# A change to a kernel

A Trainium2 kernel in Tile for eight cores. Each change is traced through the code before it is run; then its result is given, and at the end why.

## The reference

~~~python
import math
import jax, jax.numpy as jnp
from jax import lax
import numpy as np
D_MODEL = 1024
BATCH = 1
SEQ = 256
DEPTH = 2
CHUNK = 64
N_PREV_CHUNKS = 8
BAND = CHUNK * (N_PREV_CHUNKS + 1)
MAX_REL = 128
HEAD_DIM = 64
MIX_WIDTH = D_MODEL
D_SB = MIX_WIDTH // 2
D_CA = MIX_WIDTH - D_SB
H_SB = D_SB // HEAD_DIM
H_CA = D_CA // HEAD_DIM
SB_QBLOCK = 128
D_FF = int(round(8 * D_MODEL / 3 / 256)) * 256
FFN_RESIDUAL = 0.5
ALPHA = (2 * DEPTH) ** 0.25
BETA_INIT = (8 * DEPTH) ** -0.25
LN_EPS = 1e-5
RMS_EPS = 1e-6
kernel_name = "hybrid_stickbreak_chunkattn_macaron_deepnorm"
def layer_norm(x, g, b):
    xf = x.astype(jnp.float32)
    mu = jnp.mean(xf, axis=-1, keepdims=True)
    xc = xf - mu
    var = jnp.mean(xc * xc, axis=-1, keepdims=True)
    y = xc * lax.rsqrt(var + LN_EPS) * g.astype(jnp.float32) + b.astype(jnp.float32)
    return y.astype(x.dtype)
def swiglu(x, w_gate, w_up, w_down):
    return (jax.nn.silu(x @ w_gate) * (x @ w_up)) @ w_down
def head_rmsnorm(o, g):
    of = o.astype(jnp.float32)
    of = of * lax.rsqrt(jnp.mean(of * of, axis=-1, keepdims=True) + RMS_EPS)
    b, s, h, d = o.shape
    return (of.reshape(b, s, h * d) * g.astype(jnp.float32)).astype(o.dtype)
def stick_breaking_attention(q, k, v):
    seq = q.shape[2]
    scale = 1.0 / math.sqrt(q.shape[-1])
    outs = []
    for i in range(seq // SB_QBLOCK):
        q0 = i * SB_QBLOCK
        q1 = q0 + SB_QBLOCK
        qi = q[:, :, q0:q1]
        kp = k[:, :, :q1]
        vp = v[:, :, :q1]
        z = jnp.einsum('bhqd,bhkd->bhqk', qi, kp).astype(jnp.float32) * scale
        t_pos = q0 + jnp.arange(SB_QBLOCK)[:, None]
        s_pos = jnp.arange(q1)[None, :]
        causal = s_pos < t_pos
        log_keep = jnp.where(causal, jax.nn.log_sigmoid(-z), 0.0)
        log_surv = lax.cumsum(log_keep, axis=3, reverse=True) - log_keep
        w = jnp.where(causal, jnp.exp(jax.nn.log_sigmoid(z) + log_surv), 0.0)
        outs.append(jnp.einsum('bhqk,bhkd->bhqd', w.astype(v.dtype), vp))
    return jnp.concatenate(outs, axis=2)
def chunked_rel_attention(q, k, v, rel_bias):
    b, seq, h, d = q.shape
    n_chunks = seq // CHUNK
    pad = N_PREV_CHUNKS * CHUNK
    scale = 1.0 / math.sqrt(d)
    k_pad = jnp.pad(k, ((0, 0), (pad, 0), (0, 0), (0, 0)))
    v_pad = jnp.pad(v, ((0, 0), (pad, 0), (0, 0), (0, 0)))
    qi = jnp.arange(CHUNK)[:, None]
    kj = jnp.arange(BAND)[None, :]
    rel = qi + pad - kj
    bias = rel_bias[:, jnp.clip(rel, -MAX_REL, MAX_REL) + MAX_REL].astype(jnp.float32)
    neg = jnp.finfo(jnp.float32).min
    def one_chunk(c):
        start = c * CHUNK
        qc = lax.dynamic_slice_in_dim(q, start, CHUNK, axis=1)
        kc = lax.dynamic_slice_in_dim(k_pad, start, BAND, axis=1)
        vc = lax.dynamic_slice_in_dim(v_pad, start, BAND, axis=1)
        sc = jnp.einsum('bqhd,bkhd->bhqk', qc, kc).astype(jnp.float32) * scale + bias
        valid = (start - pad + jnp.arange(BAND)) >= 0
        sc = jnp.where(valid[None, None, None, :], sc, neg)
        p = jax.nn.softmax(sc, axis=-1).astype(v.dtype)
        return jnp.einsum('bhqk,bkhd->bqhd', p, vc)
    out = lax.map(one_chunk, jnp.arange(n_chunks))
    return jnp.moveaxis(out, 0, 1).reshape(b, seq, h, d)
def setup_float32(seed: int = 0) -> dict:
    key = jax.random.key(0)
    ks = jax.random.split(key, 32)
    f32 = jnp.float32
    L, D, F = DEPTH, D_MODEL, D_FF
    std_d = D ** -0.5
    std_f = F ** -0.5
    def nrm(k, shape, std):
        return jax.random.normal(k, shape, f32) * std
    def gain(k, shape):
        return 1.0 + 0.02 * jax.random.normal(k, shape, f32)
    x = jax.random.normal(ks[0], (BATCH, SEQ, D), f32)
    w_in = jnp.concatenate([
        nrm(ks[1], (L, D, D_SB), std_d),
        nrm(ks[2], (L, D, D_SB), std_d),
        nrm(ks[3], (L, D, D_SB), std_d * BETA_INIT),
        nrm(ks[4], (L, D, D_CA), std_d),
        nrm(ks[5], (L, D, D_CA), std_d),
        nrm(ks[6], (L, D, D_CA), std_d * BETA_INIT),
    ], axis=-1)
    return {
        "x": x,
        "ffn1_w_gate": nrm(ks[7], (L, D, F), std_d),
        "ffn1_w_up": nrm(ks[8], (L, D, F), std_d),
        "ffn1_w_down": nrm(ks[9], (L, F, D), std_f * BETA_INIT),
        "ln1_g": gain(ks[10], (L, D)),
        "ln1_b": 0.02 * jax.random.normal(ks[11], (L, D), f32),
        "w_in": w_in,
        "rel_bias": 0.1 * jax.random.normal(ks[12], (L, H_CA, 2 * MAX_REL + 1), f32),
        "sb_out_g": gain(ks[13], (L, D_SB)),
        "ca_out_g": gain(ks[14], (L, D_CA)),
        "w_out": nrm(ks[15], (L, MIX_WIDTH, D), MIX_WIDTH ** -0.5 * BETA_INIT),
        "ln2_g": gain(ks[16], (L, D)),
        "ln2_b": 0.02 * jax.random.normal(ks[17], (L, D), f32),
        "ffn2_w_gate": nrm(ks[18], (L, D, F), std_d),
        "ffn2_w_up": nrm(ks[19], (L, D, F), std_d),
        "ffn2_w_down": nrm(ks[20], (L, F, D), std_f * BETA_INIT),
        "ln3_g": gain(ks[21], (L, D)),
        "ln3_b": 0.02 * jax.random.normal(ks[22], (L, D), f32),
    }
def reference_float32(x, ffn1_w_gate, ffn1_w_up, ffn1_w_down, ln1_g, ln1_b, w_in, rel_bias,
              sb_out_g, ca_out_g, w_out, ln2_g, ln2_b, ffn2_w_gate, ffn2_w_up,
              ffn2_w_down, ln3_g, ln3_b):
    b, seq, _ = x.shape
    cuts = [D_SB, 2 * D_SB, 3 * D_SB, 3 * D_SB + D_CA, 3 * D_SB + 2 * D_CA]
    for l in range(DEPTH):
        x = layer_norm(ALPHA * x + FFN_RESIDUAL * swiglu(x, ffn1_w_gate[l], ffn1_w_up[l], ffn1_w_down[l]),
                       ln1_g[l], ln1_b[l])
        h = x @ w_in[l]
        qa, ka, va, qb, kb, vb = jnp.split(h, cuts, axis=-1)
        to_bhsd = lambda t, nh: t.reshape(b, seq, nh, HEAD_DIM).transpose(0, 2, 1, 3)
        oa = stick_breaking_attention(to_bhsd(qa, H_SB), to_bhsd(ka, H_SB), to_bhsd(va, H_SB))
        oa = oa.transpose(0, 2, 1, 3)
        to_bshd = lambda t, nh: t.reshape(b, seq, nh, HEAD_DIM)
        ob = chunked_rel_attention(to_bshd(qb, H_CA), to_bshd(kb, H_CA), to_bshd(vb, H_CA), rel_bias[l])
        mixed = jnp.concatenate([head_rmsnorm(oa, sb_out_g[l]), head_rmsnorm(ob, ca_out_g[l])], axis=-1)
        x = layer_norm(ALPHA * x + mixed @ w_out[l], ln2_g[l], ln2_b[l])
        x = layer_norm(ALPHA * x + FFN_RESIDUAL * swiglu(x, ffn2_w_gate[l], ffn2_w_up[l], ffn2_w_down[l]),
                       ln3_g[l], ln3_b[l])
    return x
_drawn_inputs = setup_float32
def setup_float32(seed=0):
    import zlib
    import numpy as np
    out = dict(_drawn_inputs(seed))
    spreads = {}
    factors = {}
    for name, (base, spread) in spreads.items():
        noise = np.random.default_rng([zlib.crc32(name.encode()), seed]).standard_normal(out[name].shape)
        drawn = base * np.exp(spread * noise) if base else spread * noise
        out[name] = __import__('jax').numpy.asarray(drawn.astype(out[name].dtype))
    for name, factor in factors.items():
        out[name] = (out[name] * factor).astype(out[name].dtype)
    return out
def setup_inputs():
    return {k: jnp.asarray(v).astype(jnp.bfloat16) for k, v in setup_float32(0).items()}
def reference(**inputs):
    out = reference_float32(**{k: v.astype(jnp.float32) for k, v in inputs.items()})
    return jax.tree.map(lambda v: v.astype(jnp.bfloat16), out)
~~~

## The kernel

This version passes the check below. Lines that stand in the diff are not repeated here, as marked.

~~~python
import ml_dtypes
import numpy as np
from concourse import bass, mybir
ALL = ("core_a", "core_b", "hbm")
# ... lines 5 to 11 stand in the diff
        spec[f + "_w_gate"] = (None, None, ALL)
        spec[f + "_w_up"] = (None, None, ALL)
        spec[f + "_w_down"] = (None, ALL, None)
    return spec
def kernel(tc, ins, outs):
    nc = tc.nc
# ... lines 18 to 101 stand in the diff
            t = cp.tile([128, n], bf, name=name)
            nc.gpsimd.memset(t[:], val)
            nc.gpsimd.affine_select(out=t[:], in_=t[:], pattern=pattern, compare_op=op, fill=fill, base=base, channel_multiplier=mult)
            return t
        def full(name, val, dt=bf, n=128):
            t = cp.tile([128, n], dt, name=name)
# ... lines 108 to 145 stand in the diff
                nc.tensor.transpose(tp[:, c, :], xo[:, c * 128:(c + 1) * 128], ident[0:32, 0:32])
# ... lines 147 to 155 stand in the diff
        agi = [[[cp.tile([128, 4, 16], bf, name=f"agi{s}{h}{j}") for j in range(2)] for h in range(2)] for s in range(NX - 1)]
        ago = [[[cp.tile([128, 8, 4, 16], bf, name=f"ago{s}{h}{j}") for j in range(2)] for h in range(2)] for s in range(NX - 1)]
        fin = [cp.tile([16, D], bf, name=f"fin{h}") for h in range(2)]
        fino = [cp.tile([128, D], bf, name=f"fino{h}") for h in range(2)]
# ... lines 160 to 173 stand in the diff
                    rcv[s][h][j][:].rearrange("p r c t -> p r (c t)"), src[s][h][j][:].rearrange("p r c t -> p r (c t)"),
                    remote_sem=sem, rearrange="R p S f -> S p R f")
                cc.wait_inc(sem, inc, acquire=[rcv[s][h][j][:]])
            def ag(s, h, j):
                sem = cc.sems[s * 8 + h * 4 + 2 + j]
                inc = cc.remote_dma_broadcast_einops(
# ... lines 180 to 276 stand in the diff
                for kb in range(nb):
                    nc.tensor.matmul(z[:, kb, :], ntri[:], sp[:, kb, :], start=False, stop=True, skip_group_check=True)
                    if kb < h:
# ... lines 280 to 317 stand in the diff
                for j in range(2):
                    for k, a_ in enumerate(alphas):
                        nc.tensor.matmul(P[:, 4 * j:4 * j + 4, :], a_[:], xown[h][j][:], start=(j == 0 and k == 0), stop=False, skip_group_check=True)
                for j in range(2):
                    for r in range(8):
                        nc.tensor.matmul(P[:, 4 * j:4 * j + 4, :], scale_id[:], rcv[s][h][j][:, r, :, :], start=False, stop=(r == 7), skip_group_check=True)
                yb = wk.tile([128, 8, 2, 16], bf, tag="yb", name="yb")
                nc.scalar.activation(yb[:, :, 1, :], P[:], ACT.Square)
                nc.vector.tensor_copy(yb[:, :, 0, :], P[:])
                yield
                st = ps.tile([128, 2, 16], f32, tag="sm", bufs=2, name="st")
                for c in range(8):
                    nc.tensor.matmul(st[:], mean1[:], yb[:, c, :, :], start=(c == 0), stop=(c == 7))
                m2 = wk.tile([128, 16], f32, tag="m2", name="m2")
# ... lines 332 to 356 stand in the diff
                            nc.tensor.transpose(ft[:, c, :], yo[:, 4 * j + c, :], ident[:])
                        o = fin[h][:, j * 512:(j + 1) * 512]
                        if j:
                            nc.scalar.copy(o, ft[:].rearrange("p c d -> p (c d)"))
                        else:
                            nc.vector.tensor_copy(o, ft[:].rearrange("p c d -> p (c d)"))
# ... lines 363 to 401 stand in the diff
~~~

## The check

Each version is built for the chip and then run in the instruction-level simulator with its race detector on. The run must end, and the outputs must be finite and agree with the reference within bounds. A version can fail by a data race, a semaphore race, a deadlock, NaN or inf, wrong values, a read of memory that it has not written, or a refusal by the build. The simulator fills memory that was never written with NaN and refuses most reads of bytes that still belong to an earlier tile. Tile gives a tile its slot at its first write; tiles of one tag take their slots in the order in which the code first writes them, while other ready work may be reordered; a deadlock over slots is found when the kernel is built.

## Change 1, to the kernel above

~~~diff
--- before.py
+++ after.py
@@ -5,7 +5,6 @@
 L, D, S, F, FF = 2, 1024, 256, 2816, 352
 ALPHA = (2 * L) ** 0.25
 NEG = -30000.0
-WARM = 8
 def input_shard_spec():
     spec = {"rel_bias": (None, ALL, None), "sb_out_g": (None, ALL), "ca_out_g": (None, ALL)}
     for f in ("ffn1", "ffn2"):
@@ -18,84 +17,97 @@
     bf, f32 = mybir.dt.bfloat16, mybir.dt.float32
     ACT, ALU = mybir.ActivationFunctionType, mybir.AluOpType
     AX = mybir.AxisListType
-    pid = nc.sync.partition_id()
-    pida = nc.scalar.partition_id()
+    ET = mybir.EngineType
     with (
+        tc.manual_schedule(engines={ET.PE, ET.Activation, ET.DVE, ET.SP}),
         tc.sbuf_pool(name="const", bufs=1) as cp,
         tc.sbuf_pool(name="work", bufs=2) as wk,
         tc.psum_pool(name="ps", bufs=1) as ps,
         tc.tile_pool(name="dr", bufs=1, space=bass.MemoryType.DRAM) as dr,
     ):
         nc.scalar.preload_act_table_set("natural_log_exp_and_others")
-        xr = cp.tile([128, 2, D], bf, name="xr")
-        nc.sync.dma_start(out=xr[:, 0, :], in_=ins["x"][0, 0:128, :])
-        ffw = {}
+        wm = cp.tile([128, 128], bf, name="wm")
+        nc.vector.memset(wm[:], 0.0)
+        def warm(n):
+            wt = ps.tile([128, 4, 128], f32, tag="gu", bufs=4, name="wt")
+            for _ in range(n):
+                nc.tensor.matmul(wt[:, 0, :], wm[:], wm[:], start=True, stop=True)
         paced = []
         def ld(out, in_, now=False):
             if now:
                 nc.sync.dma_start(out=out, in_=in_)
             else:
                 paced.append((out, in_))
-        def pace(ins, n):
+        def pace(after, n):
             for _ in range(min(n, len(paced))):
                 d = nc.sync.dma_start(out=paced[0][0], in_=paced[0][1])
                 paced.pop(0)
-                if ins is not None:
-                    tc.add_manual_dep(d.ins, ins.ins.name, mybir.DependencyInfo(mybir.DependencyClass.Sync, mybir.DependencyReason.DATA), reason="pace")
+                if after is not None:
+                    tc.add_manual_dep(d.ins, after.ins.name, mybir.DependencyInfo(mybir.DependencyClass.Sync, mybir.DependencyReason.DATA), reason="pace")
+        ffw, atw = {}, {}
         def load_ffn(l, f, now=False):
             g = cp.tile([128, 8, FF], bf, name=f"wg{l}{f}")
             u = cp.tile([128, 8, FF], bf, name=f"wu{l}{f}")
             d = cp.tile([128, 3, D], bf, name=f"wd{l}{f}")
-            gv = ins[f"ffn{f}_w_gate"][l].rearrange("(c p) f -> p c f", p=128)
-            uv = ins[f"ffn{f}_w_up"][l].rearrange("(c p) f -> p c f", p=128)
-            dv = ins[f"ffn{f}_w_down"][l]
-            for w, v in ((g, gv), (u, uv)):
+            for w, n in ((g, "gate"), (u, "up")):
+                v = ins[f"ffn{f}_w_{n}"][l].rearrange("(c p) f -> p c f", p=128)
                 for i in range(0, 8, 4):
                     ld(w[:, i:i + 4, :], v[:, i:i + 4, :], now)
-                if now and w is g:
-                    ld(xr[:, 1, :], ins["x"][0, 128:256, :], now)
+            dv = ins[f"ffn{f}_w_down"][l]
             for k in range(2):
                 ld(d[:, k, :], dv[k * 128:(k + 1) * 128], now)
             ld(d[0:96, 2, :], dv[256:352], now)
             ffw[l, f] = (g, u, d)
-        atw = {}
-        def load_att(l):
+        def load_att(l, now=False):
             wi = cp.tile([128, 8, 6, 64], bf, name=f"wi{l}")
             wv = ins["w_in"][l].rearrange("(c p) (g f) -> p c g f", p=128, g=6)
             for dst, g in enumerate((0, 3, 1, 4, 2, 5)):
-                ld(wi[:, :, dst, :], wv[:, :, g, bass.ds(pid * 64, 64)])
+                ld(wi[:, :, dst, :], wv[:, :, g, bass.ds(pid * 64, 64)], now)
             wo = cp.tile([128, D], bf, name=f"wo{l}")
-            ld(wo[0:64, :], ins["w_out"][l, bass.ds(pid * 64, 64), :])
-            ld(wo[64:128, :], ins["w_out"][l, bass.ds(pid * 64 + 512, 64), :])
+            ld(wo[0:64, :], ins["w_out"][l, bass.ds(pid * 64, 64), :], now)
+            ld(wo[64:128, :], ins["w_out"][l, bass.ds(pid * 64 + 512, 64), :], now)
             atw[l] = (wi, wo)
+        xr = cp.tile([128, 2, D], bf, name="xr")
+        nc.sync.dma_start(out=xr[:, 0, :], in_=ins["x"][0, 0:128, :])
         load_ffn(0, 1, True)
+        nc.sync.dma_start(out=xr[:, 1, :], in_=ins["x"][0, 128:256, :])
+        pid = nc.sync.partition_id()
         xo = cp.tile([32, D], bf, name="xo")
         for h in range(2):
-            nc.scalar.dma_start(out=xo[h * 16:(h + 1) * 16, :], in_=ins["x"][0, bass.ds(pida * 16 + h * 128, 16), :])
-        vec = cp.tile([100, 128], bf, name="vec")
+            nc.sync.dma_start(out=xo[h * 16:(h + 1) * 16, :], in_=ins["x"][0, bass.ds(pid * 16 + h * 128, 16), :])
+        vec1 = cp.tile([32, 128], bf, name="vec1")
+        vec2 = cp.tile([68, 128], bf, name="vec2")
         names = [f"ln{i}_{gb}" for i in (1, 2, 3) for gb in "gb"]
         for i, n in enumerate(names):
-            nc.scalar.dma_start(out=vec[i * 16:(i + 1) * 16, :], in_=ins[n].rearrange("l (c p) -> (l c) p", p=128))
-        nc.scalar.dma_start(out=vec[96:98, 0:64], in_=ins["sb_out_g"][:, :])
-        nc.scalar.dma_start(out=vec[96:98, 64:128], in_=ins["ca_out_g"][:, :])
+            v, o = (vec1, i * 16) if i < 2 else (vec2, (i - 2) * 16)
+            ld(v[o:o + 16, :], ins[n].rearrange("l (c p) -> (l c) p", p=128), i < 2)
+        sm_loads = list(paced)
+        paced.clear()
+        sm_loads.append((vec2[64:66, 0:64], ins["sb_out_g"][:, :]))
+        sm_loads.append((vec2[64:66, 64:128], ins["ca_out_g"][:, :]))
         tb = {}
         for l in range(L):
             rb = ins["rel_bias"]
             scr = dr.tile([1, 256], bf, name=f"scr{l}")
-            nc.scalar.dma_start(out=scr[0:1, 0:128], in_=rb[l, 0:1, 129:257])
             last = rb[l, 0:1, 256:257]
-            nc.scalar.dma_start(out=scr[0:1, 128:256].rearrange("a (b c) -> (a b) c", c=1),
-                              in_=bass.AP(tensor=last.tensor, offset=last.offset, ap=[[0, 128], [1, 1]]))
             t0 = cp.tile([128, 128], bf, name=f"t0{l}")
             t1 = cp.tile([128, 128], bf, name=f"t1{l}")
             r0 = rb[l, 0:1, 1:256]
-            nc.scalar.dma_start(out=t0[:], in_=bass.AP(tensor=r0.tensor, offset=r0.offset, ap=[[1, 128], [1, 128]]))
             s0 = scr[0:1, :]
-            nc.scalar.dma_start(out=t1[:], in_=bass.AP(tensor=s0.tensor, offset=s0.offset, ap=[[1, 128], [1, 128]]))
+            sm_loads += [
+                (scr[0:1, 0:128], rb[l, 0:1, 129:257]),
+                (scr[0:1, 128:256].rearrange("a (b c) -> (a b) c", c=1), bass.AP(tensor=last.tensor, offset=last.offset, ap=[[0, 128], [1, 1]])),
+                (t0[:], bass.AP(tensor=r0.tensor, offset=r0.offset, ap=[[1, 128], [1, 128]])),
+                (t1[:], bass.AP(tensor=s0.tensor, offset=s0.offset, ap=[[1, 128], [1, 128]])),
+            ]
             tb[l] = (t0, t1)
         load_att(0)
+        wo0 = [paced.pop(), paced.pop()]
+        paced += sm_loads[4:9] + wo0 + [sm_loads[9]] + sm_loads[0:2]
         load_ffn(0, 2)
+        paced += sm_loads[2:4]
         load_ffn(1, 1)
+        paced += sm_loads[10:]
         load_att(1)
         load_ffn(1, 2)
         def tri(name, val, fill, pattern, base, mult, op, n=128):
@@ -108,38 +120,39 @@
             nc.gpsimd.memset(t[:], val)
             return t
         ident = tri("ident", 1.0, 0.0, [[-1, 128]], 0, 1, ALU.is_equal)
+        one = full("one", 1.0, f32, 1)
         half = tri("half", 0.5, 0.0, [[-1, 128]], 0, 1, ALU.is_equal)
+        a_hi = float(np.float32(ALPHA).astype(ml_dtypes.bfloat16))
+        alphas = [tri(f"alpha{i}", v, 0.0, [[-1, 128]], 0, 1, ALU.is_equal) for i, v in enumerate((a_hi, ALPHA - a_hi))]
+        mean1 = full("mean1", 1.0 / D)
         flip = tri("flip", 1.0, 0.0, [[1, 128]], -127, 1, ALU.is_equal)
         ntri = tri("ntri", -1.0, 0.0, [[-1, 128]], 0, 1, ALU.is_ge)
         strict = tri("strict", 0.0, NEG, [[1, 128]], 0, -1, ALU.is_gt)
-        a_hi = float(np.float32(ALPHA).astype(ml_dtypes.bfloat16))
-        alphas = [tri(f"alpha{i}", v, 0.0, [[-1, 128]], 0, 1, ALU.is_equal) for i, v in enumerate((a_hi, ALPHA - a_hi))]
         nones = full("nones", -1.0)
-        mean1 = full("mean1", 1.0 / D)
         bd = full("bd", 0.0)
         nc.gpsimd.memset(bd[0:64, 0:64], 1.0 / 64)
         nc.gpsimd.memset(bd[64:128, 64:128], 1.0 / 64)
-        e5 = full("e5", 1e-5, f32, 1)
         e6 = full("e6", 1e-6, f32, 1)
-        one = full("one", 1.0, f32, 1)
         qlo = full("qlo", 1.0)
         nc.gpsimd.memset(qlo[:, 64:128], 0.0)
         khi = full("khi", NEG)
         nc.gpsimd.memset(khi[:, 0:64], 0.0)
         xT = [[cp.tile([128, 8, 4, 16], bf, name=f"xT{h}{j}") for j in range(2)] for h in range(2)]
         def transpose_x(h):
-            for c in range(8):
-                tp = ps.tile([128, 128], bf, tag="gu", bufs=4, name="tp")
-                nc.tensor.transpose(tp[:], xr[:, h, c * 128:(c + 1) * 128], ident[:])
-                o = xT[h][c // 4][:, :, c % 4, :]
-                i = tp[:].rearrange("p (r t) -> p r t", t=16)
-                if c % 2:
+            for j in range(2):
+                tp = ps.tile([128, 4, 128], bf, tag="gu", bufs=4, name="tp")
+                for c in range(4):
+                    nc.tensor.transpose(tp[:, c, :], xr[:, h, (4 * j + c) * 128:(4 * j + c + 1) * 128], ident[:])
+                o = xT[h][j][:].rearrange("p r c t -> p c r t")
+                i = tp[:].rearrange("p c (r t) -> p c r t", t=16)
+                if j:
                     nc.scalar.copy(o, i)
                 else:
                     nc.vector.tensor_copy(o, i)
         x0 = [[cp.tile([128, 4, 16], bf, name=f"x0{h}{j}") for j in range(2)] for h in range(2)]
         xown = [x0[0], x0[1]]
-        vt = cp.tile([128, 98], f32, name="vt")
+        vt1 = cp.tile([128, 32], f32, name="vt1")
+        vt2 = cp.tile([128, 66], f32, name="vt2")
         def transpose_small():
             tp = ps.tile([128, 8, 32], bf, tag="sm", bufs=2, name="tpo")
             for c in range(8):
@@ -147,9 +160,13 @@
             for h in range(2):
                 for j in range(2):
                     nc.vector.tensor_copy(x0[h][j][:], tp[:, 4 * j:4 * j + 4, h * 16:(h + 1) * 16])
-            tp = ps.tile([128, 98], bf, tag="sm", bufs=2, name="tpv")
-            nc.tensor.transpose(tp[:], vec[0:98, :], ident[0:98, 0:98])
-            nc.vector.tensor_copy(vt[:], tp[:])
+            tp = ps.tile([128, 32], bf, tag="sm", bufs=2, name="tpv")
+            nc.tensor.transpose(tp[:], vec1[:], ident[0:32, 0:32])
+            nc.vector.tensor_copy(vt1[:], tp[:])
+        def transpose_vec2():
+            tp = ps.tile([128, 66], bf, tag="sm", bufs=2, name="tpw")
+            nc.tensor.transpose(tp[:], vec2[0:66, :], ident[0:66, 0:66])
+            nc.vector.tensor_copy(vt2[:], tp[:])
         NX = 6
         src = [[[cp.tile([128, 8, 4, 16], bf, name=f"src{s}{h}{j}") for j in range(2)] for h in range(2)] for s in range(NX)]
         rcv = [[[cp.tile([128, 8, 4, 16], bf, name=f"rcv{s}{h}{j}") for j in range(2)] for h in range(2)] for s in range(NX)]
@@ -160,14 +177,7 @@
         louts = [t[:] for s in rcv + ago for h in s for t in h] + [t[:] for t in fino]
         Ks = [cp.tile([128, 2, 128], bf, name=f"K{l}") for l in range(L)]
         Vs = [cp.tile([128, 2, 128], bf, name=f"V{l}") for l in range(L)]
-        def evac(acc, j, s, h):
-            o = src[s][h][j][:].rearrange("p s c t -> p c s t")
-            a = acc[:].rearrange("p c (s t) -> p c s t", t=16)
-            if j:
-                nc.vector.tensor_copy(o, a)
-            else:
-                nc.scalar.copy(o, a)
-        with tc.collective(replica_groups=[list(range(8))], shared_outs=louts, sems=8 * NX) as cc, tc.manual_schedule(engines={mybir.EngineType.PE}):
+        with tc.collective(replica_groups=[list(range(8))], shared_outs=louts, sems=8 * NX) as cc:
             def a2a(s, h, j):
                 sem = cc.sems[s * 8 + h * 4 + j]
                 inc = cc.remote_dma_broadcast_einops(
@@ -180,97 +190,112 @@
                     ago[s][h][j][:].rearrange("p r c t -> p r (c t)"), agi[s][h][j][:].rearrange("p c t -> p (c t)"),
                     remote_sem=sem, repeat="R p f -> S p R f")
                 cc.wait_inc(sem, inc, acquire=[ago[s][h][j][:]])
-            def warm(n):
-                wt = ps.tile([128, 128], f32, tag="gu", bufs=4, name="wt")
-                for _ in range(n):
-                    nc.tensor.matmul(wt[:], nones[:], mean1[:], start=True, stop=True)
-            def proj(specs, xs):
-                for j in range(2):
-                    for p, w in specs:
+            def evac(acc, j, s, h):
+                o = src[s][h][j][:].rearrange("p s c t -> p c s t")
+                a = acc[:].rearrange("p c (s t) -> p c s t", t=16)
+                if j:
+                    nc.vector.tensor_copy(o, a)
+                else:
+                    nc.scalar.copy(o, a)
+                a2a(s, h, j)
+            def proj(p, ws, xs):
+                for j in range(2):
+                    for m, w in enumerate(ws):
                         for c in range(4 * j, 4 * j + 4):
-                            mm = nc.tensor.matmul(p, w(c), xs[j][:, :, c % 4, :], start=(c == 0), stop=(c == 7))
+                            mm = nc.tensor.matmul(p(m), w(c), xs[j][:, :, c % 4, :], start=(c == 0 and m == 0), stop=(c == 7), skip_group_check=True)
                 return mm
-            def ffn(s, h, l, f):
+            def ffn(s, h, l, f, step, paced_after):
                 g, u, d = ffw[l, f]
                 xs = xT[h]
-                hT = wk.tile([128, 3, 128], bf, tag="hT", name="hT")
-                sg = []
                 ms = [(0, 128), (128, 128), (256, 96)]
-                def silu(pg, n):
-                    gc = wk.tile([128, 128], f32, tag="gc", bufs=3, name="gc")
-                    nc.vector.tensor_scalar(out=gc[0:n], in0=pg[0:n], scalar1=-40.0, scalar2=None, op0=ALU.max)
-                    e = wk.tile([128, 128], f32, tag="e", bufs=3, name="e")
-                    nc.scalar.activation(e[0:n], gc[0:n], ACT.Exp, scale=-1.0)
-                    nc.scalar.activation(e[0:n], e[0:n], ACT.Ln, bias=one[0:n])
-                    nc.scalar.activation(e[0:n], e[0:n], ACT.Exp, scale=-1.0)
-                    q = wk.tile([128, 128], f32, tag="sg", bufs=3, name="sg")
-                    nc.vector.tensor_tensor(out=q[0:n], in0=gc[0:n], in1=e[0:n], op=ALU.mult)
-                    sg.append(q)
-                pgs = [ps.tile([128, 128], f32, tag="gu", bufs=4, name=f"pg{m}") for m in range(3)]
-                for grp in ((0, 1), (2,)):
-                    mm = proj([(pgs[m][0:ms[m][1], :], lambda c, m=m: g[:, c, ms[m][0]:sum(ms[m])]) for m in grp], xs)
-                    for m in grp:
-                        silu(pgs[m], ms[m][1])
-                    yield mm
-                for m, (o, n) in enumerate(ms):
-                    pu = ps.tile([128, 128], f32, tag="gu", bufs=4, name="pu")
-                    mm = proj([(pu[0:n, :], lambda c: u[:, c, o:o + n])], xs)
-                    nc.vector.tensor_tensor(out=hT[0:n, m, :], in0=sg[m][0:n], in1=pu[0:n], op=ALU.mult)
-                    yield mm
+                hT = [wk.tile([128, 128], bf, tag=f"hT{m}", name=f"hT{m}") for m in range(3)]
+                pg = ps.tile([128, 2, 128], f32, tag="gu", bufs=4, name="pg")
+                gc = wk.tile([128, 2, 128], f32, tag="gc", name="gc")
+                e = wk.tile([128, 2, 128], f32, tag="e", name="e")
+                pg2 = ps.tile([128, 128], f32, tag="gu", bufs=4, name="pg2")
+                gc2 = wk.tile([128, 128], f32, tag="gc2", name="gc2")
+                e2 = wk.tile([128, 128], f32, tag="e2", name="e2")
+                pus = []
+                def up(m):
+                    o, n = ms[m]
+                    pu = ps.tile([128, 128], f32, tag="gu", bufs=4, name=f"pu{m}")
+                    proj(lambda _: pu[0:n, :], [lambda c: u[:, c, o:o + n]], xs)
+                    pus.append(pu)
+                def hmul(m, q):
+                    n = ms[m][1]
+                    nc.vector.tensor_tensor(out=hT[m][0:n], in0=q, in1=pus[m][0:n], op=ALU.mult)
+                mm = proj(lambda m: pg[:, m, :], [lambda c: g[:, c, 0:128], lambda c: g[:, c, 128:256]], xs)
+                paced_after(mm)
+                nc.vector.tensor_scalar(out=gc[:], in0=pg[:], scalar1=-40.0, scalar2=None, op0=ALU.max)
+                nc.scalar.activation(e[:], gc[:], ACT.Exp, scale=-1.0)
+                step()
+                nc.scalar.activation(e[:], e[:], ACT.Ln, bias=one[:])
+                proj(lambda m: pg2[0:96, :], [lambda c: g[:, c, 256:352]], xs)
+                nc.vector.tensor_scalar(out=gc2[0:96], in0=pg2[0:96], scalar1=-40.0, scalar2=None, op0=ALU.max)
+                step()
+                nc.scalar.activation(e[:], e[:], ACT.Exp, scale=-1.0)
+                up(0)
+                nc.scalar.activation(e2[0:96], gc2[0:96], ACT.Exp, scale=-1.0)
+                step()
+                nc.vector.tensor_tensor(out=gc[:], in0=gc[:], in1=e[:], op=ALU.mult)
+                nc.scalar.activation(e2[0:96], e2[0:96], ACT.Ln, bias=one[0:96])
+                nc.scalar.activation(e2[0:96], e2[0:96], ACT.Exp, scale=-1.0)
+                up(1)
+                hmul(0, gc[:, 0, :])
+                step()
+                hmul(1, gc[:, 1, :])
+                up(2)
+                nc.vector.tensor_tensor(out=gc2[0:96], in0=gc2[0:96], in1=e2[0:96], op=ALU.mult)
+                hmul(2, gc2[0:96])
                 accs = [ps.tile([128, 4, 128], f32, tag="acc", bufs=2, name=f"acc{j}") for j in range(2)]
-                for m0 in ((0, 1), (2,)):
+                for m in range(3):
                     for j in range(2):
+                        n = ms[m][1]
                         for c in range(4):
-                            for m in m0:
-                                n = ms[m][1]
-                                cc_ = (4 * j + c) * 128
-                                nc.tensor.matmul(accs[j][:, c, :], d[0:n, m, cc_:cc_ + 128], hT[0:n, m, :],
-                                                 start=(m == 0 and c == 0), stop=(m == 2), skip_group_check=True)
-                        if m0 == (2,):
+                            cc_ = (4 * j + c) * 128
+                            nc.tensor.matmul(accs[j][:, c, :], d[0:n, m, cc_:cc_ + 128], hT[m][0:n],
+                                             start=(m == 0 and c == 0), stop=(m == 2), skip_group_check=True)
+                        if m == 2:
                             evac(accs[j], j, s, h)
-                            late.append((s, h, j))
-                        yield None
-            def att(s, h, l):
+            def att(s, h, l, step, paced_after):
                 wi, wo = atw[l]
                 xs = xT[h]
                 K, V = Ks[l], Vs[l]
                 nb = h + 1
-                pq = ps.tile([128, 128], f32, tag="gu", bufs=4, name="pq")
-                pk = ps.tile([128, 128], f32, tag="gu", bufs=4, name="pk")
+                xc = wk.tile([128, 8, 128], bf, tag="xc", name="xc")
+                for j in range(2):
+                    nc.vector.tensor_copy(xc[:, 4 * j:4 * j + 4, :].rearrange("p c (r t) -> p c r t", t=16), xs[j][:].rearrange("p r c t -> p c r t"))
+                pqk = ps.tile([128, 2, 128], f32, tag="gu", bufs=4, name="pqk")
                 pv = ps.tile([128, 128], f32, tag="gu", bufs=4, name="pv")
-                proj([(pq[:], lambda c: wi[:, c, 0:2, :]), (pk[:], lambda c: wi[:, c, 2:4, :])], xs)
-                xc = wk.tile([128, 8, 128], bf, tag="xc", name="xc")
-                for j in range(2):
-                    nc.vector.tensor_copy(xc[:, 4 * j:4 * j + 4, :].rearrange("p c (r t) -> p c r t", t=16), xs[j][:].rearrange("p r c t -> p c r t"))
+                mm = proj(lambda m: pqk[:, m, :], [lambda c: wi[:, c, 0:2, :], lambda c: wi[:, c, 2:4, :]], xs)
                 Q = wk.tile([128, 128], bf, tag="Q", name="Q")
-                nc.scalar.activation(Q[:], pq[:], ACT.Copy, scale=0.125)
-                nc.vector.tensor_copy(K[:, h, :], pk[:])
-                yield None
+                nc.scalar.activation(Q[:], pqk[:, 0, :], ACT.Copy, scale=0.125)
+                nc.vector.tensor_copy(K[:, h, :], pqk[:, 1, :])
                 for c in range(8):
                     mm = nc.tensor.matmul(pv[:], xc[:, c, :], wi[:, c, 4:6, :], start=(c == 0), stop=(c == 7))
-                nc.vector.tensor_copy(V[:, h, :], pv[:])
-                yield mm
+                paced_after(mm)
                 z = ps.tile([128, 2, 128], f32, tag="gu", bufs=4, name="z")
-                for kb in range(nb):
-                    nc.tensor.matmul(z[:, kb, :], K[0:64, kb, :], Q[0:64, :], start=(kb == 0), stop=(kb < h), skip_group_check=True)
-                nc.tensor.matmul(z[:, h, :], ident[:], strict[:], start=False, stop=True, skip_group_check=True)
+                nc.tensor.matmul(z[:, h, :], ident[:], strict[:], start=True, stop=False, skip_group_check=True)
+                for kb in range(nb):
+                    nc.tensor.matmul(z[:, kb, :], K[0:64, kb, :], Q[0:64, :], start=False, stop=True, skip_group_check=True)
                 sc = ps.tile([128, 2, 128], f32, tag="gu", bufs=4, name="sc")
-                for kb in range(nb):
-                    nc.tensor.matmul(sc[:, kb, :], Q[64:128, :], K[64:128, kb, :], start=(kb == 0), stop=False, skip_group_check=True)
-                    nc.tensor.matmul(sc[:, kb, :], tb[l][h - kb][:], flip[:], start=False, stop=(kb < h), skip_group_check=True)
-                nc.tensor.matmul(sc[:, h, :], qlo[0:1, :], khi[0:1, :], start=False, stop=True, skip_group_check=True)
-                yield None
+                nc.tensor.matmul(sc[:, h, :], qlo[0:1, :], khi[0:1, :], start=True, stop=False, skip_group_check=True)
+                for kb in range(nb):
+                    nc.tensor.matmul(sc[:, kb, :], tb[l][h - kb][:], flip[:], start=False, stop=False, skip_group_check=True)
+                    nc.tensor.matmul(sc[:, kb, :], Q[64:128, :], K[64:128, kb, :], start=False, stop=True, skip_group_check=True)
                 ab = wk.tile([128, 2, 128], f32, tag="ab", name="ab")
                 nc.scalar.activation(ab[:, 0:nb], z[:, 0:nb], ACT.Abs)
+                nc.vector.tensor_copy(V[:, h, :], pv[:])
                 nc.scalar.activation(ab[:, 0:nb], ab[:, 0:nb], ACT.Exp, scale=-1.0)
-                nc.scalar.activation(ab[:, 0:nb], ab[:, 0:nb], ACT.Ln, bias=one[:])
-                sp = wk.tile([128, 2, 128], bf, tag="sp", name="sp")
-                nc.vector.scalar_tensor_tensor(out=sp[:, 0:nb], in0=z[:, 0:nb], scalar=0.0, in1=ab[:, 0:nb], op0=ALU.max, op1=ALU.add)
                 nm = wk.tile([128, 1], f32, tag="nm", name="nm")
                 nc.vector.tensor_reduce(out=nm[:], in_=sc[:, 0:nb], axis=AX.XY, op=ALU.max, negate=True)
+                nc.scalar.activation(ab[:, 0:nb], ab[:, 0:nb], ACT.Ln, bias=one[:])
                 p = wk.tile([128, 2, 128], bf, tag="p", name="p")
                 sm = wk.tile([128, 1], f32, tag="sm", name="sm")
                 nc.scalar.activation(p[:, 0:nb], sc[:, 0:nb], ACT.Exp, bias=nm[:], accum_out=sm[:])
+                step()
+                sp = wk.tile([128, 2, 128], bf, tag="sp", name="sp")
+                nc.vector.scalar_tensor_tensor(out=sp[:, 0:nb], in0=z[:, 0:nb], scalar=0.0, in1=ab[:, 0:nb], op0=ALU.max, op1=ALU.add)
                 nc.vector.reciprocal(out=sm[:], in_=sm[:])
                 dg = wk.tile([128, 128], bf, tag="dg", name="dg")
                 nc.vector.tensor_scalar(out=dg[:], in0=ident[:], scalar1=sm[:], scalar2=None, op0=ALU.mult)
@@ -280,38 +305,41 @@
                         nc.tensor.matmul(z[:, kb, :], nones[:], sp[:, h, :], start=False, stop=True, skip_group_check=True)
                 w = wk.tile([128, 2, 128], bf, tag="w", name="w")
                 nc.scalar.activation(w[:, 0:nb], z[:, 0:nb], ACT.Exp)
+                step()
                 pT = ps.tile([128, 2, 128], f32, tag="gu", bufs=4, name="pT")
                 for kb in range(nb):
                     nc.tensor.matmul(pT[:, kb, :], p[:, kb, :], dg[:], start=True, stop=True)
                 pTs = wk.tile([128, 2, 128], bf, tag="pTs", name="pTs")
                 nc.vector.tensor_copy(pTs[:, 0:nb], pT[:, 0:nb])
-                yield None
-                o = ps.tile([128, 128], f32, tag="sm", bufs=2, name="o")
+                step()
+                warm(6)
+                o_ = ps.tile([128, 4, 128], f32, tag="acc", bufs=2, name="o")
+                o = o_[:, 0, :]
+                for kb in range(nb):
+                    nc.tensor.matmul(o[0:64, :], V[:, kb, 0:64], w[:, kb, :], start=(kb == 0), stop=(kb == h), skip_group_check=True)
                 for kb in range(nb):
                     nc.tensor.matmul(o[64:128, :], V[:, kb, 64:128], pTs[:, kb, :], start=(kb == 0), stop=(kb == h), skip_group_check=True)
-                for kb in range(nb):
-                    nc.tensor.matmul(o[0:64, :], V[:, kb, 0:64], w[:, kb, :], start=(kb == 0), stop=(kb == h), skip_group_check=True)
-                yield None
                 sq = wk.tile([128, 128], bf, tag="sq", name="sq")
-                nc.scalar.activation(sq[:], o[:], ACT.Square)
-                ms = ps.tile([128, 128], f32, tag="sm", bufs=2, name="ms")
-                nc.tensor.matmul(ms[:], bd[:], sq[:], start=True, stop=True)
-                yield None
+                nc.scalar.activation(sq[:], o, ACT.Square)
+                step()
+                ms_ = ps.tile([128, 4, 128], f32, tag="acc", bufs=2, name="ms")
+                ms = ms_[:, 0, :]
+                nc.tensor.matmul(ms, bd[:], sq[:], start=True, stop=True)
+                warm(8)
                 rs = wk.tile([128, 128], f32, tag="rs", name="rs")
-                nc.scalar.activation(rs[:], ms[:], ACT.Ln, bias=e6[:])
+                nc.scalar.activation(rs[:], ms, ACT.Ln, bias=e6[:])
                 nc.scalar.activation(rs[:], rs[:], ACT.Exp, scale=-0.5)
                 mx = wk.tile([128, 128], bf, tag="mx", name="mx")
-                nc.vector.scalar_tensor_tensor(out=mx[:], in0=o[:], scalar=vt[:, 96 + l:97 + l], in1=rs[:], op0=ALU.mult, op1=ALU.mult)
+                nc.vector.scalar_tensor_tensor(out=mx[:], in0=o, scalar=vt2[:, 64 + l:65 + l], in1=rs[:], op0=ALU.mult, op1=ALU.mult)
                 for j in range(2):
                     acc = ps.tile([128, 4, 128], f32, tag="acc", bufs=2, name=f"acc{j}")
                     for c in range(4):
                         cc_ = (4 * j + c) * 128
                         nc.tensor.matmul(acc[:, c, :], wo[:, cc_:cc_ + 128], mx[:], start=True, stop=True, skip_group_check=True)
                     evac(acc, j, s, h)
-                    late.append((s, h, j))
-                    yield None
+                warm(8)
             def ln(s, h, l, i, scale_id):
-                gcol = (i - 1) * 32 + l * 8
+                vt, gcol = (vt1, l * 8) if i == 1 else (vt2, (i - 2) * 32 + l * 8)
                 gv = vt[:, gcol:gcol + 8].unsqueeze(2).to_broadcast([128, 8, 16])
                 bv = vt[:, gcol + 16:gcol + 24].unsqueeze(2).to_broadcast([128, 8, 16])
                 P = ps.tile([128, 8, 16], f32, tag="sm", bufs=2, name="P")
@@ -332,25 +360,29 @@
                 nc.scalar.activation(m2[:], st[:, 0, :], ACT.Square)
                 mu = wk.tile([128, 16], f32, tag="mu", name="mu")
                 nc.vector.tensor_copy(mu[:], st[:, 0, :])
+                yield
                 nc.vector.scalar_tensor_tensor(out=m2[:], in0=st[:, 1, :], scalar=1e-5, in1=m2[:], op0=ALU.add, op1=ALU.subtract)
                 nc.scalar.activation(m2[:], m2[:], ACT.Ln)
                 nc.scalar.activation(m2[:], m2[:], ACT.Exp, scale=-0.5)
                 y = wk.tile([128, 8, 16], f32, tag="y", name="y")
                 nc.vector.tensor_tensor(out=y[:], in0=P[:], in1=mu[:].unsqueeze(1).to_broadcast([128, 8, 16]), op=ALU.subtract)
                 nc.vector.tensor_tensor(out=y[:], in0=y[:], in1=gv, op=ALU.mult)
+                yield
+                last = s == NX - 1
+                yo = wk.tile([128, 8, 16], bf, tag="yo", name="yo") if last else None
                 rb_ = m2[:].unsqueeze(1).to_broadcast([128, 4, 16])
-                if s < NX - 1:
-                    for j in range(2):
-                        yj = y[:, 4 * j:4 * j + 4, :]
-                        nc.vector.tensor_tensor(out=yj, in0=yj, in1=rb_, op=ALU.mult)
-                        nc.vector.tensor_tensor(out=agi[s][h][j][:], in0=yj, in1=bv[:, 4 * j:4 * j + 4, :], op=ALU.add)
+                yj = [y[:, 4 * j:4 * j + 4, :] for j in range(2)]
+                for j in range(2):
+                    nc.vector.tensor_tensor(out=yj[j], in0=yj[j], in1=rb_, op=ALU.mult)
+                for j in range(2):
+                    o = yo[:, 4 * j:4 * j + 4, :] if last else agi[s][h][j][:]
+                    nc.vector.tensor_tensor(out=o, in0=yj[j], in1=bv[:, 4 * j:4 * j + 4, :], op=ALU.add)
+                    if not last:
                         ag(s, h, j)
+                if not last:
                     xown[h] = agi[s][h]
                     xT[h] = ago[s][h]
                 else:
-                    yo = wk.tile([128, 8, 16], bf, tag="yo", name="yo")
-                    nc.vector.tensor_tensor(out=y[:], in0=y[:], in1=m2[:].unsqueeze(1).to_broadcast([128, 8, 16]), op=ALU.mult)
-                    nc.vector.tensor_tensor(out=yo[:], in0=y[:], in1=bv, op=ALU.add)
                     for j in range(2):
                         ft = ps.tile([16, 4, 128], bf, tag="gu", bufs=4, name="ft")
                         for c in range(4):
@@ -363,39 +395,33 @@
                     sem = cc.sems[s * 8 + h * 4 + 2]
                     inc = cc.remote_dma_broadcast_einops(fino[h][:], fin[h][:], remote_sem=sem, repeat="R t f -> S (R t) f")
                     cc.wait_inc(sem, inc, acquire=[fino[h][:]])
-                    nc.sync.dma_start(out=outs[0][0, h * 128:(h + 1) * 128, :], in_=fino[h][:])
-            late = []
-            quota = {0: 8, 1: 2, 2: 3, 3: 3, 4: 3, 5: 4, 6: 4, 7: 4, 8: 3, 9: 4}
+                    stores.append((outs[0][0, h * 128:(h + 1) * 128, :], fino[h][:]))
+            stores = []
+            quota = {0: 3, 1: 8, 2: 7, 3: 5, 4: 5, 5: 5, 6: 5, 7: 5, 8: 4, 9: 4}
             wins = [(l * 3 + i, h, l, i + 1) for l in range(L) for i in range(3) for h in range(2) if l * 3 + i < NX]
             prev = None
+            warm(24)
             transpose_x(0)
             for s, h, l, stage in wins:
                 k = 2 * s + h
                 if k == 1:
                     transpose_x(1)
                     transpose_small()
+                if k == 2:
+                    transpose_vec2()
+                def step():
+                    if prev is not None:
+                        next(prev, None)
+                def paced_after(mm):
+                    pace(mm, quota.get(k, 0))
                 if stage == 2:
-                    main, at = att(s, h, l), (2, 2)
+                    att(s, h, l, step, paced_after)
                 else:
-                    main, at = ffn(s, h, l, 1 if stage == 1 else 2), (2, 3)
-                for i, mm in enumerate(main):
-                    if mm is not None and quota.get(k, 0):
-                        n = quota[k] if stage == 2 or s == 0 else 1
-                        quota[k] -= n
-                        pace(mm, n)
-                    if prev is not None:
-                        for a in at:
-                            if a == i:
-                                with tc.high_priority():
-                                    next(prev, None)
-                if prev is not None:
-                    with tc.high_priority():
-                        for _ in prev:
-                            pass
-                warm(WARM)
-                while late:
-                    a2a(*late.pop(0))
+                    ffn(s, h, l, 1 if stage == 1 else 2, step, paced_after)
+                step()
                 prev = ln(s, h, l, stage, ident if stage == 2 else half)
             for _ in prev:
                 pass
             pace(None, len(paced))
+            for o, i in stores:
+                nc.sync.dma_start(out=o, in_=i)
~~~

### Trace

1. The diff in order.
   - `WARM` goes. `pid` moves, and the scalar-queue loads become `nc.sync` loads.
   - `manual_schedule` grows from PE to PE, Activation, DVE and SP.
   - `wm` [128,128] is new, and `warm` on tag `gu` moves up and reads it.
   - `vec` [100,128] splits into `vec1` [32,128] and `vec2` [68,128]. Small loads go into `sm_loads`, which is spliced into `paced`.
   - Constants are reordered and `e5` is dropped. `transpose_x` packs four transposes per `gu` bank.
   - `vt` splits into `vt1`/`vt2`, with a new `transpose_vec2` on tag `sm`.
   - `evac` calls `a2a` itself. `proj` takes a shared bank with one start.
   - `ffn` and `att` become plain functions with `step` and `paced_after`. `o` and `ms` move to tag `acc`.
   - `ln` gets more yields. Quotas are new, stores are deferred, and `transpose_vec2` runs at `k == 2`.

2. Names and first writers. `wm` is memset on DVE before `warm(24)`. `pid` is set before `load_att` and the `xo` loads call on it. `one` is made before any `ffn`. The removed `e5` has no reader in the printed `ln`, which uses the immediate 1e-5. `alphas` and `mean1` only move. `vt` inside `ln` is now local: `vt1` with gcol 0 or 8, b at +16, top column 31 of 32; `vt2` with gcol up to 40, b up to 63, and column `64 + l` up to 65 of 66. The shapes fit.

3. PSUM space: `gu` 4, `acc` 2 and `sm` 2 one-bank slots give 8 banks. Does program order ever need a fifth `gu` slot?
   - In `ffn` the first writes run pg, pg2, pu0, pu1, pu2. At pu2, pg was already read by the `gc` max, so its slot is free.
   - In the final windows `ft` comes at step four. By then pg, pg2 and pu0 are finished and only pu1 is live.
   - In `att`, pqk, pv, z and sc take four slots. pT needs pqk's slot, read earlier by `Q` and `K`; `warm(6)` comes after pv, sc and z were last read.
   
   Every release precedes the request in program order. No cycle here.

4. `acc`: o_, then ms_, then two accs. o_ is last read by `mx` and ms_ by the Ln, both before `acc0`'s first write. `sm`: P and st live together, and the small transposes run at the start of k=1 and k=2, when the pending `ln` generator has not begun. Two slots suffice.

5. Accumulation bits. In `proj` the only start is at c=0, m=0. Does m=1 then add to old data? The Trainium skill's PSUM page says the start clears the bits of the whole 2 KiB bank over the written quadrants, and a matmul without it overwrites where the bit is clear. So `pg[:, 1, :]` is overwritten at c=0 and accumulated after. For z at h=1, `strict` starts in block 1, block 0 is overwritten by its first K matmul, and block 1 adds. sc is the same: `qlo`/`khi` start, then `tb` and `Q` add. h=0 has one block. `o`'s halves lie in separate quadrants. These close.

6. Generator steps. `ln` has three yields, so four calls finish it. `ffn` makes four `step()` calls plus one after the window; `att` makes four plus one. `xT[h]` is thus replaced during window k+1, before window k+2 reads it. `xown[h]` follows the same path.

7. Build the load list by hand. `load_ffn(0, 1, True)` and `vec1` issue at once. The `vec2` loads of ln2_g, ln2_b, ln3_g and ln3_b go to `paced` and become `sm_loads[0:4]`; `paced.clear()` empties the list. Indices 4 and 5 are the two out gains, 6 to 9 layer 0's bias loads, 10 to 13 layer 1's.

   `load_att(0)` adds 8, and the two `wo` are popped. After `paced += sm_loads[4:9] + wo0 + [sm_loads[9]] + sm_loads[0:2]` the positions are:
   - 0–5 wi, 6–7 out gains, 8–9 scr, 10 t0;
   - 11–12 wo, 13 t1, 14 ln2_g, 15 ln2_b;
   - 16–22 ffn(0,2), 23 ln3_g, 24 ln3_b;
   - 25–31 ffn(1,1), 32–35 layer 1 bias;
   - 36–43 att(1), 44–50 ffn(1,2).
   
   Total 51.

8. Issued counts from `quota`: 3 after k=0, 11 after k=1, 18 after k=2, 23 after k=3, then 28, 33, 38, 43, 47, 51. Check weights against use:
   - k=2 reads wi (0–5) and t0 (10): issued within 11. wo (11–12) is issued mid-window, before its matmul.
   - k=3 reads t1 (13): within 18.
   - k=4 reads ffn(0,2) up to 22: within 23.
   - k=6 reads up to 31: within 33.
   - k=8 reads wi1 up to 41: within 43, and wo1's last load (43) is issued inside k=8 before its use.
   - k=10 reads up to 50: within 51.
   
   All matrix weights are in time.

9. Does `vec2` arrive in time? `if k == 2: transpose_vec2()` sits before `att(...)`, so before k=2's `paced_after`. At that point 11 loads have been issued, positions 0 to 10. Of `vec2` only positions 6 and 7 are among them, which write rows 64:66. Rows 0:32 (positions 14, 15) are issued later inside k=2's `att`, and rows 32:64 (positions 23, 24) only during k=4.

10. Could something else fill rows 0:64? `vec2 = cp.tile([68, 128], ...)` has no memset; its only writers are the six loads. `pace` is reached only through `paced_after` and the final `pace(None, len(paced))`. The reader is `nc.tensor.transpose(tp[:], vec2[0:66, :], ident[0:66, 0:66])`, which takes all 66 rows. The late loads come after this read in program order, so they follow it as overwrites; the dependency tracked is write-after-read. Nothing can move them in front, and `transpose_vec2` is never called again.

11. Consequence. The transpose reads 64 rows of SBUF never written, which the simulator holds as NaN. `vt2` would carry it into `ln2`, and into `mx` if the sum through the identity spreads it. Tag reuse is not involved, because `const` has one slot per name.

12. Other places. Final stores in `stores` follow the generator's `wait_inc`. Pacing dependencies point from a DMA back to an earlier matmul, so they close no cycle. SBUF growth is small (about 2 KB a partition: `wm`, 256 bytes, the split `vec`, and the wider `gc` and `e` tiles).

13. Weighing. The banks, slots and accumulation close. The certain fault on every schedule is `transpose_vec2` at k=2 reading rows 0:64 before their loads are issued. NaN downstream is its consequence, so a read of unwritten memory is expected first, with a NaN report as the nearest alternative.

Verdict before the run: it reads memory that it has not written, or goes out of bounds (chance of passing: 4 in 100).

### Result

The version produced NaN or inf.

~~~text
concourse.bass_interp.WorkerFailure: Worker process crashed during simulation: 1 (exit code 1), 2 (exit code 1), 3 (exit code 1), 4 (exit code 1), 5 (exit code 1), 6 (exit code 1), 7 (exit code 1), 8 (exit code 1)
Worker 1 raised bass_rust.NonfiniteError: tpw_638 has 8192 nan elements, 96.96969696969697%
(The other workers' errors are in this exception's `raised`, and on stderr.)
~~~

## Trying a fix

Step 9 of the trace found this fault. The message's `tpw_638` is the PSUM tile of `transpose_vec2`: its 8192 NaN elements are 64 unloaded rows times 128 partitions, and 64 of 66 columns is 96.97 percent. All six `vec2` loads must be issued before k=2.

~~~diff
--- before.py
+++ after.py
@@ -104,7 +104,6 @@
         load_att(0)
         wo0 = [paced.pop(), paced.pop()]
-        paced += sm_loads[4:9] + wo0 + [sm_loads[9]] + sm_loads[0:2]
+        paced += sm_loads[4:6] + sm_loads[0:4] + sm_loads[6:9] + wo0 + [sm_loads[9]]
         load_ffn(0, 2)
-        paced += sm_loads[2:4]
         load_ffn(1, 1)
         paced += sm_loads[10:]
@@ -398,5 +397,5 @@
                     stores.append((outs[0][0, h * 128:(h + 1) * 128, :], fino[h][:]))
             stores = []
-            quota = {0: 3, 1: 8, 2: 7, 3: 5, 4: 5, 5: 5, 6: 5, 7: 5, 8: 4, 9: 4}
+            quota = {0: 3, 1: 9, 2: 7, 3: 6, 4: 5, 5: 5, 6: 5, 7: 5, 8: 4, 9: 4}
             wins = [(l * 3 + i, h, l, i + 1) for l in range(L) for i in range(3) for h in range(2) if l * 3 + i < NX]
             prev = None
~~~

Positions 0 to 11 now hold `wi` and all six `vec2` loads, and 12 are issued before k=2. The bias tables and `wo` fill 12 to 17 and are issued inside k=2 before their readers. `ffn(0,2)` fills 18 to 24, with 25 issued before k=4; later positions keep their places and all 51 still go out. No space is added. The remaining risk is a fault that the NaN stopped the simulator from reaching, such as a race in the reordered collectives. Chance of passing: 85 in 100.

The patched version passed the check.

The run confirms the load order and that no second fault stopped this version; it was not run on a chip. The patch cures the fault, but neither hunk was tested alone. "must be issued before k=2" holds only while the transpose stays there: the LN columns of `vt2` are first read in k=3. The patch also moves other loads later: layer 0's `scr` and `t0` now wait for k=2's last `pv` matmul. Another place is the transpose: with change 1's list and quotas it could be split, the gains at k=2, the ln2 rows at k=3 and the ln3 rows at k=5, since the ln3 loads (positions 23 and 24) are issued only in k=4 and their columns are first read in k=5. That version was not run.

## Why change 1 failed

A transpose that runs once keeps only what its source held at that point, and a load issued later in program order is an overwrite that the read does not wait for. Both come from the code: `vec2` has no memset, and `pace` issues only as far as `quota` allows.

Before the change the lines were protected because every load of the single `vec` was issued directly on the scalar queue, ahead of its transpose.

On a chip the fault would harm too, by the code: the transpose runs once, before the ln2 and ln3 loads are issued, so `vt2` would keep whatever bytes SBUF held instead of the gains and biases. Such a run is not run.

The trace in hindsight. The forecast of a failure, and its cause, were right; the kind it named first, a read of unwritten memory, was not the one reported. Step 9 decided it, and the patched version, which issues those loads earlier, passed.

Step 13 is wrong in one place: "a read of unwritten memory is expected first, with a NaN report as the nearest alternative". The NaN was reported in the output of that very transpose, and the message names no unwritten read.

Step 11's doubt about `mx`, "if the sum through the identity spreads it", is settled: 256 elements, the two gain columns, were not NaN. Steps 7 and 8 recount correctly.

To carry over. When a change splits a tile's loads into a paced list, number the list, sum the quotas up to each one-shot reader, and check that every row it reads has been issued before it in program order.
